# A change to a kernel

A Trainium2 kernel in raw Bass. Each change is traced through the code before it is run; then its result is given, and at the end why.

## The inputs

From the reference program:

~~~python
D_MODEL = 1024
BATCH = 1
SEQ = 256
DEPTH = 2
RET_HEAD_DIM = 128
RET_WIDTH = D_MODEL // 2
RET_HEADS = RET_WIDTH // RET_HEAD_DIM
HGRN_HEAD_DIM = 128
HGRN_WIDTH = D_MODEL - RET_WIDTH
HGRN_HEADS = HGRN_WIDTH // HGRN_HEAD_DIM
MIX_WIDTH = RET_WIDTH + HGRN_WIDTH
IN_WIDTHS = [RET_WIDTH] * 4 + [HGRN_WIDTH] * 5
IN_COLS = sum(IN_WIDTHS)
RET_CHUNK = 128
HGRN_CHUNK = 64
ROPE_BASE = 10000.0
N_EXPERTS = 16
CAPACITY_FACTOR = 2
EXPERT_FF = 1024
NORM_EPS = 1e-6
GRID_W = 64
CTX_LEN = 256
N_MIXERS = 2
N_POOL_GROUPS = 4
POOL_WINDOWS = (2, 4, 8, 16)
POOL_GROUP_DIM = D_MODEL // N_POOL_GROUPS
HEAD_DIM = 128
N_Q_HEADS = D_MODEL // HEAD_DIM
N_KV_HEADS = 2
Q_PER_KV = N_Q_HEADS // N_KV_HEADS
QKV_DIM = (N_Q_HEADS + 2 * N_KV_HEADS) * HEAD_DIM
ROPE_THETA = 10000.0
Q_BLOCK = 128
D_FF = 4 * D_MODEL
N_MOD = 6
EPS = 1e-6
N_POOL_LAYERS = (DEPTH + 1) // 2
N_ATTN_LAYERS = DEPTH // 2
_drawn_inputs = setup_inputs
def setup_inputs(seed=0):
    out = dict(first_inputs(seed))
    for name, value in second_inputs(seed + 1).items():
        if name != "x":
            out[name + "_2"] = value
    return out
def setup_inputs(seed=0):
    import zlib
    import numpy as np
    out = dict(_drawn_inputs(seed))
    spreads = {}
    factors = {'ret_norm_g': 3.622,
     'hgrn_norm_g': 3.33,
     'lower_bounds': 7.72,
     'norm2_g': 2.814,
     'final_norm_g': 2.946,
     'g_mix_pre_2': 3.313,
     'g_mlp_post_2': 2.847,
     'g_q_2': 8.0,
     'g_k_2': 8.0,
     'g_mix_post_2': 5.041,
     'pool_scale_2': 2.768}
    for name, (base, spread) in spreads.items():
        noise = np.random.default_rng([zlib.crc32(name.encode()), seed]).standard_normal(out[name].shape)
        drawn = base * np.exp(spread * noise) if base else spread * noise
        out[name] = __import__('jax').numpy.asarray(drawn.astype(out[name].dtype))
    for name, factor in factors.items():
        out[name] = (out[name] * factor).astype(out[name].dtype)
    return out
~~~

## The kernel

This version passes the check below. Parts that the changes do not touch are left out, as marked.

~~~python
from contextlib import ExitStack
import numpy as np
import concourse.bass as bass
from concourse import mybir
ALU = mybir.AluOpType
ACT = mybir.ActivationFunctionType
F32 = mybir.dt.float32
F32R = mybir.dt.float32r
BF16 = mybir.dt.bfloat16
U8 = mybir.dt.uint8
U32 = mybir.dt.uint32
AX = mybir.AxisListType
P = 128
D = 1024
KC = D // P
S = 256
NT = S // P
# ... lines 18 to 21 left out
NEXP = 16
# ... lines 23 to 28 left out
HEAD_SCALE = float(P) ** -0.5
WINDOWS = (2, 4, 8, 16)
GRID_W = 64
SLOT = 4096
RING1 = 6
RING2 = (2, 4)
LEVELS = (1, 2, 4, 8, 16, 32, 64)
# ... lines 36 to 45 left out
for _name, _w in (("ident", P), ("cos", NT * P), ("sin", NT * P), ("decay", H4 * 3 * P),
                  ("sel", 2), ("token", NT), ("delta", NEXP)):
# ... lines 48 to 50 left out
RQ, RK, RV, RG, HQ, HFF, HFB, HI, HG = range(9)
ADA = "ada"
def mixer_items():
# ... lines 54 to 59 stand in the diff
    es = ExitStack()
    at = [16512]
    here = {}
    def place(name, shape, dtype=F32, where=None):
        size = int(np.prod(shape[1:])) * (1 if dtype == U8 else 2 if dtype == BF16 else 4)
        offset = at[0] if where is None else here[where]
        here[name] = offset
        if where is None:
            at[0] += (size + 31) // 32 * 32
        return nc.alloc_sbuf_tensor_at(name, list(shape), dtype, offset=offset)
    ring = place("ring", [P, RING1, SLOT])
# ... lines 71 to 87 left out
    xs = place("xs", [P, NT, D])
    xT = place("xT", [P, KC, S])
# ... lines 90 to 149 left out
    w_low = place("w_low", [P, RING2[1], SLOT], F32R, where="ring")
# ... lines 151 to 153 left out
    w_high = place("w_high", [P, 2, SLOT], F32R)
# ... lines 155 to 165 left out
    q_sq = place("q_square", [P, NT, D], where="xs2")
# ... lines 167 to 170 left out
    q_raw = place("q_raw", [P, NT, D], where="x_full")
    oT = place("oT", [P, NQ, S], where="x_full")
    at[0] = here["x_full"] + NT * D * 4
    kv = place("kv", [P, 2 * NT, 2, 2 * P])
    at[0] = here["consts_sb"] + 4 * CONSTS["decay"][0]
# ... lines 176 to 181 stand in the diff
    def S_(name):
        if name not in sems:
            sems[name] = es.enter_context(nc.semaphore(name))
        return sems[name]
    landed = [S_(f"landed{i}") for i in range(RING1)]
    weights_used = S_("weights_used")
    bank_full = [S_(f"bank_full{i}") for i in range(8)]
    bank_free = [S_(f"bank_free{i}") for i in range(8)]
    def C(name, i=None, n=1):
        a, b = COLS[name]
        return col[:, a:b] if i is None else col[:, a + i:a + i + n]
# ... lines 193 to 195 left out
    ident = K("ident")
    items, count = {}, [0, [0] * RING1]
    def item(name, slot, dmas):
# ... lines 199 to 220 stand in the diff
                [("mix2", layer, n) for n in range(1 if layer == 0 else 5)]
                + [("mlp", layer, n) for n in range(16)]):
            item(name, order[n % RING2[layer]], 1)
    def wait_landed(pe, name):
        slot, _, value = items[name]
        pe.wait_ge(landed[slot], value)
        return ring[:, slot, :]
    filled, frees, where_is, read_by = [0] * 8, [0] * 8, {}, {}
    def take(pe, name, bank, readers=1):
        if frees[bank]:
            pe.wait_ge(bank_free[bank], frees[bank])
        frees[bank] += readers
        read_by[name] = (bank_free[bank], frees[bank])
        where_is[name] = (bank, None, None)
        return psum[bank]
# ... lines 236 to 240 left out
    def fill_and_release(ins, name, item_name):
        where_is[name] = (where_is[name][0], weights_used, items[item_name][1] + 1)
        ins.then_inc(weights_used, 1)
    def full(eng, name):
        bank, sem, value = where_is[name]
        eng.wait_ge(sem, value)
        return psum[bank]
    def freed(eng, name):
# ... lines 249 to 254 stand in the diff
        def __call__(self, op):
            def run(*args, **kw):
                assert self.mine != "none", "the instruction before signals nothing"
                if self.mine:
                    self.eng.wait_ge(*self.mine)
# ... lines 260 to 262 left out
        def then_inc(self, sem, n, value=None):
            self.ins.then_inc(sem, n)
            self.totals[id(sem)] = self.totals.get(id(sem), 0) + n
            self.mine = (sem, value or self.totals[id(sem)])
        def tick(self, _=None):
# ... lines 268 to 273 stand in the diff
    mlp_base = [items[("mlp", l, 0)][1] for l in range(DEPTH)]
    hid_done, out_done = [0, 4 * 8], [0, 8 * 8]
    block = es.enter_context(nc.Block())
    @block.tensor
    def _(pe):
        mm, turn = nc.tensor.matmul, nc.tensor.transpose
        turned = [None]
        def transposes(tag, src, ready, first=4):
            for t in range(NT):
                ready(t)
                for b in range(4):
                    bank = (first + b) % 8
                    ps = take(pe, (tag, b), bank) if t == 0 else psum[bank]
                    for c in (2 * b, 2 * b + 1):
                        at_ = (c % 2) * S + t * P
                        ins = turn(ps[:, at_:at_ + P], src(t)[:, c * P:(c + 1) * P], ident)
# ... lines 290 to 292 left out
        def wait_turned(c=KC - 1):
            freed(pe, (turned[0], c // 2))
        def rows_ready(name):
            seen = [0]
            def ready(t):
                seen[0] += 1
# ... lines 299 to 304 stand in the diff
                pe.wait_ge(S_("silu_c_ready"), 2)
            ps = take(pe, tag, 6)
            for k in range(2):
                for g in range(4):
                    ins = mm(ps[32 * g:32 * g + 32, :], cT[:, 2 * g + k, :], w[:, 2 * g + k, :],
                             start=k == 0, stop=k == 1)
            fill_and_release(ins, tag, l_item)
        def ada_columns(layer, n, tag):
            freed(pe, ("ada", layer, n))
            ps = take(pe, tag, 7)
            for j in range(4):
                ins = mm(ps[:, 2 * j:2 * j + 2], ada_s[:, j * P:(j + 1) * P], K("sel"),
# ... lines 317 to 320 left out
        for l in range(DEPTH):
            transposes(("x1", l), lambda t: xs[:, t, :], xs_ready)
            proj_bank = [0]
            def take_proj(name, readers=1):
# ... lines 325 to 355 stand in the diff
                        fill(ins, name)
            def turn_ret(i):
                pe.wait_ge(S_("rot_ready"), (2 * l + i) * NT + NT)
                for pair in range(2):
                    name = ("retT", l, i, pair)
                    ps = take(pe, name, 4 + 2 * i + pair)
                    for head in (2 * pair, 2 * pair + 1):
                        for t in range(NT):
                            at_ = (head % 2) * S + t * P
                            ins = turn(ps[:, at_:at_ + P], rot[:, i, t, head * P:(head + 1) * P],
# ... lines 366 to 378 left out
            def hgrn_same():
# ... lines 380 to 382 left out
                for t in range(2):
                    name = ("same", l, t)
                    ps = take(pe, name, 4 + t)
                    for j in range(H4):
                        head, tile = (4 * t + j) // 2, j % 2
                        part = slice(tile * P, (tile + 1) * P)
# ... lines 389 to 475 left out
            def late_columns(n):
                name = ("ada_c", l, "late")
                freed(pe, ("ada", l, n))
                if n == ADA_LATE[0]:
                    late_bank[0] = take(pe, name, 7)
                for j in range(4):
                    at_ = 8 * (n - ADA_EARLY) + 2 * j
                    ins = mm(late_bank[0][:, at_:at_ + 2], ada_s[:, j * P:(j + 1) * P], K("sel"),
                             start=True, stop=True)
                if n == ADA_LATE[-1]:
                    fill(ins, name)
            def mix_ready(t):
                freed(pe, ("ret_o", l, t))
                freed(pe, ("hgrn_o", l, t))
            transposes(("mix", l), lambda t: xs[:, t, :], mix_ready)
# ... lines 491 to 504 stand in the diff
                        fill(ins, name)
            late_ada(ADA_LATE[0])
            transposes(("x2", l), lambda t: xs[:, t, :], xs_ready)
# ... lines 508 to 510 left out
            ps = take(pe, name, 4)
# ... lines 512 to 527 left out
            for b in range(4):
                ps = take(pe, ("moe", l, b), b)
                mm(ps[:, :], zeros[:, :], zeros[:, :].unsqueeze(1).broadcast_to([P, 4, P]),
                   start=True, stop=False,
                   skip_group_check=True)
# ... lines 533 to 543 left out
            with pe.Fori(0, NEXP) as e:
# ... lines 545 to 558 left out
                for n in range(4):
                    sl, _, value = land[n]
                    pe.wait_ge(landed[sl], value + 32 * e)
                    w = ring[:, sl, :].rearrange("p (k a f) -> p k a f", k=2, a=2)
                    for k in range(2):
                        for g in range(4):
                            ins = mm(psum[4][32 * g:32 * g + 32, :], xeT[:, 2 * n + k, :],
                                     w[:, k, :, 256 * g:256 * (g + 1)],
                                     start=n == 0 and k == 0, stop=n == 3 and k == 1,
                                     skip_group_check=True)
                    ins.then_inc(weights_used, 1)
# ... lines 570 to 575 left out
                for n in range(2):
                    sl, _, value = land[4 + n]
                    pe.wait_ge(landed[sl], value + 16 * e)
# ... lines 579 to 585 left out
                    ins.then_inc(weights_used, 1)
                pe.wait_ge(S_("y_left_ready"), done + 1)
                pe.wait_ge(S_("y_right_ready"), done + 1)
                for half in range(2):
                    for t in range(NT):
                        ins = mm(psum[2 * half + t][:, :], GT[:, t * P:(t + 1) * P],
                                 Y[:, half * 512:(half + 1) * 512], start=False, stop=False,
                                 skip_group_check=True)
                ins.then_inc(S_("scattered"), 1)
        def post_rows(tag, n):
            for i in range(n):
                pe.wait_ge(S_("diag_ready"), rows_done[0] + 1)
                for half in range(2):
                    name = (tag, i, half)
                    ps = take(pe, name, 2 * (rows_done[0] % 2) + half)
                    ins = mm(ps[:, :], ones[:, :],
                             dg[:, 4 * half:4 * half + 4, :].rearrange("p a b -> p (a b)"),
                             start=True, stop=True)
# ... lines 604 to 614 stand in the diff
            first = [items[("mlp", l, n)][0] for n in range(4)]
            base_h, base_o = hid_done[l], out_done[l]
            h_high, h_low = mlp_parts[l]
            def parts(n, c):
                return [w.rearrange("p (c n) -> p c n", c=c)
                        for w in (w_high[:, n % 2, :], w_low[:, first[n], :])]
            pe.wait_ge(S_("x_split"), base_h // 32 * 2 + streams)
            with pe.Fori(0, 4) as i:
                for b in range(2):
                    pe.wait_ge(S_("w_split"), 4 * i + (16 * l + b + 1))
                    wh, wl = parts(b, KC)
                    for j in range(4):
                        k = 4 * b + j
                        pe.wait_ge(S_("relu_ready"), i * 8 + (base_h + k + 1))
                        for c in range(KC):
                            part = slice(j * P, (j + 1) * P)
# ... lines 631 to 635 left out
                        else:
                            ins.then_inc(weights_used, 1)
                for b in range(2):
                    pe.wait_ge(S_("w_split"), 4 * i + (16 * l + b + 3))
                    wh, wl = parts(2 + b, 4)
                    pe.wait_ge(S_("hidden_ready"), i * 8 + (base_h + 2 + 4 * (b + 1)))
                    for t in range(tiles):
                        for half in range(2):
                            k = (b * tiles + t) * 2 + half
                            pe.wait_ge(S_("out_added"), i * (4 * tiles) + (base_o + k + 5))
                            for c in range(4):
                                row = slice(t * P, (t + 1) * P)
                                part = slice(half * 512, (half + 1) * 512)
# ... lines 649 to 651 left out
                            if (t, half) == (tiles - 1, 1):
                                ins.then_inc(weights_used, 1)
# ... lines 654 to 693 left out
        def project(t, n, name, bank, it, last):
            w = wait_landed(pe, it).rearrange("p (c n) -> p c n", c=KC)
# ... lines 696 to 773 left out
        for t in range(NT):
            for n in range(2):
                it = ("mix2", 1, 3 + n)
                w = wait_landed(pe, it).rearrange("p (c n) -> p c n", c=KC)
# ... lines 778 to 791 left out
    def _(act):
        turn = InTurn(act, "act_step")
        raw = nc.scalar.activation
        f, step, free = turn(raw), turn.tick, turn.free
# ... lines 796 to 799 left out
        def norm_stats(tiles, ready, src, junk, width=D, first=0):
# ... lines 801 to 803 left out
            cols_ = slice(first, first + tiles)
            f(std[:, cols_], ssq[:, cols_], ACT.Sqrt, bias=eps[:, :],
              scale=1.0 / width).then_inc(S_("std_ready"), 1)
        def odd_chunks(tag, out, gain, shift=None):
            for b in (1, 3):
                ps = full(act, (tag, b))
                for c in (2 * b, 2 * b + 1):
                    kw = {} if shift is None else {"bias": shift(c)}
                    at_ = (c % 2) * S
                    ins = f(out(c), ps[:, at_:at_ + S], ACT.Identity, scale=gain(c), **kw)
# ... lines 814 to 819 stand in the diff
                      masks).then_inc(S_("masks"), 16)
        act.wait_ge(S_("ones_ready"), 1)
        act.wait_ge(S_("cols"), 16)
        expect("lower_shifted")
        f(lb[:, 2, :, :], lb[:, 2, :, :], ACT.Exp).then_inc(S_("lower_exp"), 1)
        for i, name in enumerate(("c", "c_ctx")):
            f(cT[:, :, i], C(name), ACT.Silu).then_inc(S_("silu_c_ready"), 1)
        def x_tile_ready(l):
            def ready(t):
                if l == 0:
                    act.wait_ge(S_("x_landed"), 16)
                else:
                    for half in range(2):
                        freed(act, ("moe", l - 1, 2 * half + t))
# ... lines 834 to 840 stand in the diff
                    ps = full(act, name)
                    part = slice(2 * pair, 2 * pair + 2)
# ... lines 843 to 848 stand in the diff
                    step(f(hf[:, d, head, :], hf[:, d, head, :], ACT.Identity,
                           scale=lb[:, 1, l, head:head + 1], bias=lb[:, 0, l, head:head + 1]))
                    ins = f(hk[:, d, head, :], hk[:, d, head, :], ACT.Identity,
                            scale=lb[:, 2, l, head:head + 1])
                    if head < H4 - 1:
                        step(ins)
                ins.then_inc(S_("forget_ready"), 1)
                for pair in range(2):
                    name = ("retT", l, d, pair)
                    ps = full(act, name)
                    free(f(retT[:, d, 2 * pair:2 * pair + 2, :],
                           ps[:, :].rearrange("p (a t) -> p a t", a=2), ACT.Copy), name)
            for pair in range(2):
                name = ("proj", l, HQ, pair)
# ... lines 863 to 868 stand in the diff
                ps = full(act, name)
                free(f(AD[:, 4 * t:4 * t + 4, :], ps[:, :].rearrange("p (a t) -> p a t", a=4),
                       ACT.Copy), name)
            where = {RV: ret_v, HI: hg_v, RG: ret_gate, HG: hg_gate}
            u, ada_n = 0, 0
            for n, kind in enumerate(mixer_items()):
                if kind == ADA:
                    name = ("ada", l, ada_n)
                    ps = full(act, name)
                    free(f(ada_s[:, :], ps[:, :], ACT.Copy), name)
                    ada_n += 1
                elif kind in where:
                    for t in range(NT):
                        name = ("proj", l, kind, t)
                        ps = full(act, name)
                        func = ACT.Silu if kind in (RG, HG) else ACT.Copy
                        free(f(where[kind][:, t, :], ps[:, :], func), name)
                        for _ in range(2):
                            if units[u][0] == P:
                                name = ("unit", l, u)
                                ps = full(act, name)
                                free(f(AO[:, units[u][1], :, :],
# ... lines 891 to 896 stand in the diff
                        ps = full(act, name)
                        f(sq[:, t, :], ps[:, :], ACT.Square).then_inc(S_("ret_sq_ready"), 1)
                    for t in range(NT):
                        name = ("hgrn_o", l, t)
                        ps = full(act, name)
                        step(f(xs[:, t, W4:D], ps[:, :], ACT.Square,
                               accum_out=ssq[:, t:t + 1]))
                    f(std[:, 0:NT], ssq[:, 0:NT], ACT.Sqrt, bias=eps[:, :],
                      scale=1.0 / W4).then_inc(S_("std_ready"), 1)
                    expect("ret_sum_ready")
                    f(rstat[:, 1, :, :], rstat[:, 0, :, :], ACT.Sqrt, bias=eps[:, :],
# ... lines 908 to 914 stand in the diff
            def ada_row(n):
                name = ("ada", l, n)
                ps = full(act, name)
                free(f(ada_s[:, :], ps[:, :], ACT.Copy), name)
            for t in range(NT):
                norm_stats(1, lambda _, t=t: out_ready(t), lambda _, t=t: h[:, t, :],
                           lambda _, t=t: xs[:, t, :], first=t)
            ada_row(ADA_LATE[0])
            odd_chunks(("x2", l), lambda c: xT[:, c, :], lambda c: C("norm2_g", KC * l + c))
# ... lines 924 to 934 left out
            with act.Fori(0, NEXP) as e:
# ... lines 936 to 938 left out
                raw(GT[:, :], psum[5][:, 0:S], ACT.Copy).then_inc(S_("gate_T_ready"), 1)
                act.wait_ge(weights_used, 6 * e + (moe_base[l] + 4))
                raw(silu_g[:, :], psum[4][:, 0:256], ACT.Silu).then_inc(S_("silu_g_ready"), 1)
                act.wait_ge(S_("hid_T_full"), done + 1)
                raw(hidT[:, :, :], psum[6][:, 0:S].rearrange("p (a b) -> p a b", a=2),
                  ACT.Copy).then_inc(S_("hid_T_ready"), 1)
                act.wait_ge(weights_used, 6 * e + (moe_base[l] + 6))
                raw(Y[:, 0:512], psum[5][:, :], ACT.Copy).then_inc(S_("y_left_ready"), 1)
# ... lines 947 to 954 left out
        def pre_norm(first, tiles=NT):
            norm_stats(tiles, next_rows, lambda t: x4[:, first + t, :],
                       lambda t: xs2[:, first + t, :], first=first)
        def post_norm(first, tiles=NT, ready=lambda t: expect("ys_ready")):
# ... lines 959 to 964 left out
        def mlp(l, T):
            base_h, base_i = hid_done[l], mlp_base[l]
            def high(i, n):
                slot, number, value = items[("mlp", l, n % 4)]
                shift = n // 4
                act.wait_ge(landed[slot], per_item[l] * (i + shift) + value)
                act.wait_ge(weights_used, 4 * (i + shift) + (number - 1))
                raw(w_high[:, n % 2, :], ring[:, slot, :],
                    ACT.Copy).then_inc(S_("w_high_ready"), 1)
            def relus(i, b, units):
                for j in units:
                    if j < 3:
                        act.wait_ge(S_("hidden_full"), 6 * i + (24 * l + 3 * b + j + 1))
                    else:
                        act.wait_ge(weights_used, 4 * i + (base_i + b + 1))
# ... lines 980 to 1036 left out
        for t in range(NT):
# ... lines 1038 to 1047 left out
            f(qst[:, 1, heads], qst[:, 0, heads], ACT.Sqrt, bias=eps[:, :],
              scale=1.0 / P).then_inc(S_("q_std_ready"), 1)
        for t in range(2 * NT):
# ... lines 1051 to 1056 left out
            f(kst[:, 1, heads], kst[:, 0, heads], ACT.Sqrt, bias=eps[:, :],
              scale=1.0 / P).then_inc(S_("k_std_ready"), 1)
# ... lines 1059 to 1092 left out
    def _(dve):
        turn = InTurn(dve, "dve_step")
        tick, step, free = turn.tick, turn.tick, turn.free
        v = nc.vector
        tt, ts, stt = turn(v.tensor_tensor), turn(v.tensor_scalar), turn(v.scalar_tensor_tensor)
# ... lines 1098 to 1104 left out
        def normalise(tiles, src, out, signal, first=0):
# ... lines 1106 to 1110 left out
        def even_chunks(tag, out, gain, shift=None):
            for b in (0, 2):
                ps = full(dve, (tag, b))
                for c in (2 * b, 2 * b + 1):
                    at_ = (c % 2) * S
                    if shift is None:
                        ins = ts(out(c), ps[:, at_:at_ + S], gain(c), None, ALU.mult)
                    else:
                        ins = ts(out(c), ps[:, at_:at_ + S], gain(c), shift(c), ALU.mult,
                                 ALU.add)
# ... lines 1121 to 1126 stand in the diff
        tt(lb[:, 2, :, :], low, lb[:, 0, 0:1, :].broadcast_to([P, DEPTH, H4]),
           ALU.subtract).then_inc(S_("lower_shifted"), 1)
        expect("lower_exp")
        step(tt(lb[:, 0, 0, :], lb[:, 2, 0, :], lb[:, 2, 1, :], ALU.add))
        step(reciprocal(lb[:, 0, 1, :], lb[:, 0, 0, :]))
        step(tt(lb[:, 1, :, :], lb[:, 2, :, :], lb[:, 0, 1:2, :].broadcast_to([P, DEPTH, H4]),
                ALU.mult))
        step(tt(lb[:, 0, 1, :], lb[:, 1, 0, :], lb[:, 1, 1, :], ALU.add))
        tick(tt(lb[:, 0, 0, :], lb[:, 1, 0, :], lb[:, 1, 0, :], ALU.subtract))
        step(tt(lb[:, 0, 1, :], lb[:, 0, 1, :], lb[:, 1, 0, :], ALU.subtract))
        step(ts(lb[:, 1, :, :], lb[:, 0, :, :], -1.0, 1.0, ALU.mult, ALU.add))
        ts(lb[:, 2, :, :], lb[:, 1, :, :], HEAD_SCALE, None,
           ALU.mult).then_inc(S_("lower_ready"), 1)
        dve.wait_ge(S_("masks"), 16)
        copy(mask[:, :, :, :].rearrange("p a b c -> p (a b c)"),
             AD[:, :, :].rearrange("p a b -> p (a b)")[:, 0:len(LEVELS) * P]).then_inc(
            S_("masks_ready"), 1)
# ... lines 1144 to 1150 stand in the diff
            for i, kind in enumerate((RQ, RK)):
                for t in range(NT):
                    name = ("proj", l, kind, t)
# ... lines 1154 to 1156 left out
                    tick(tt(rope_t[:, 0, :].rearrange("p (h d) -> p h d", h=H4), rows_,
                            cos[:, t, :].unsqueeze(1).broadcast_to([P, H4, P]), ALU.mult))
                    for b in range(2):
                        ins = tt(rope_t[:, 1, :].rearrange("p (h b d) -> p h b d", h=H4, b=2)
                                 [:, :, b, :], halves[:, :, 1 - b, :],
                                 sin[:, t, b, :].unsqueeze(1).broadcast_to([P, H4, 64]), ALU.mult)
                        if b == 0:
                            tick(ins)
# ... lines 1165 to 1170 stand in the diff
            decay = K("decay").rearrange("p (h c) -> p h c", h=H4)
            for head in range(H4):
                name = ("ret_s", l, head)
                ps = full(dve, name)
                tick(tt(RS_[:, 0, head, :], ps[:, 0:S], decay[:, head, P:3 * P], ALU.mult))
                free(tt(RS_[:, 1, head, :], ps[:, S:2 * S], decay[:, head, 0:2 * P], ALU.mult),
# ... lines 1177 to 1179 left out
            def prepare(u):
                m, d = units[u]
                q_half, k_half = (1, 0) if d == 0 else (0, 1)
                if m > 1:
                    if u == 2:
                        expect("kdec_ready")
                    if m == P:
                        part = slice(k_half * P, (k_half + 1) * P)
# ... lines 1188 to 1193 left out
                if m == P:
                    part = slice(q_half * P, (q_half + 1) * P)
# ... lines 1196 to 1247 left out
            for kind in mixer_items()[5:]:
# ... lines 1249 to 1256 left out
                if kind == HG:
# ... lines 1258 to 1274 left out
                    step(reciprocal(rstat[:, 2, :, :], rstat[:, 1, :, :]))
                    for t in range(NT):
                        freed(dve, ("proj", l, RG, t))
                        gate = ret_gate[:, t, :].rearrange("p (h d) -> p h d", h=H4)
                        step(tt(gate, gate, rstat[:, 2, t, :].unsqueeze(2)
                                .broadcast_to([P, H4, P]), ALU.mult))
                        name = ("ret_o", l, t)
                        free(tt(xs[:, t, 0:W4], psum[where_is[name][0]][:, :],
# ... lines 1283 to 1289 stand in the diff
                    ps = full(dve, name)
                    part = slice(n * 512, (n + 1) * 512)
                    free(tt(h[:, t, part], h[:, t, part], ps[:, :], ALU.add), name)
                if t:
                    normalise(1, lambda _: h[:, t - 1, :], lambda _: xs[:, t - 1, :],
                              "xs_ready", first=t - 1)
            normalise(1, lambda _: h[:, NT - 1, :], lambda _: xs[:, NT - 1, :], "xs_ready",
                      first=NT - 1)
            ada_bias(ADA_EARLY - 1)
            even_chunks(("x2", l), lambda c: xT[:, c, :], lambda c: C("norm2_g", KC * l + c))
# ... lines 1300 to 1314 left out
            for r in range(CAP // 8):
                part = slice(8 * r, 8 * r + 8)
# ... lines 1317 to 1333 left out
            if l == DEPTH - 1:
                for l2 in range(DEPTH):
                    for which, pre in enumerate(("g_mix_pre", "g_mlp_pre")):
                        for s in range(2):
                            at_ = (3 * which + 1) * KC
# ... lines 1339 to 1358 left out
            with dve.Fori(0, NEXP) as e:
# ... lines 1360 to 1367 left out
                dve.wait_ge(weights_used, 6 * e + (moe_base[l] + 4))
                nc.vector.tensor_tensor(hidE[:, :], silu_g[:, :], psum[4][:, 256:512],
                   ALU.mult).then_inc(S_("hid_e_ready"), 1)
                dve.wait_ge(weights_used, 6 * e + (moe_base[l] + 6))
                nc.vector.tensor_copy(Y[:, 512:D], psum[6][:, :]).then_inc(S_("y_right_ready"), 1)
            dve.wait_ge(S_("scattered"), (l + 1) * NEXP + 1)
# ... lines 1374 to 1384 left out
        def normalise_x4(first, tiles=NT):
# ... lines 1386 to 1391 left out
        def add_branch(tag, i, row, first, tiles=NT):
# ... lines 1393 to 1422 left out
        def mlp(l, streams, after):
# ... lines 1424 to 1427 left out
            def low(i, n):
                slot = items[("mlp", l, n % 4)][0]
                dve.wait_ge(S_("w_high_ready"), 4 * i + (16 * l + n + 1))
                vector.tensor_tensor(w_low[:, slot, :], ring[:, slot, :],
                                     w_high[:, n % 2, :].bitcast(F32),
                                     ALU.subtract).then_inc(S_("w_split"), 1)
            def squares(i, b, units):
                if 0 in units:
                    dve.wait_ge(weights_used, 4 * i + (base_i - 1 + b))
                for j in units:
# ... lines 1438 to 1444 left out
                    vector.tensor_tensor(h_low[:, b, j, 0:T], q,
                                         h_high[:, b, j, 0:T].bitcast(F32),
                                         ALU.subtract).then_inc(S_("hidden_ready"), 1)
            def sums(i, b, some):
                for t in some:
                    for half in range(2):
                        k = (b * tiles + t) * 2 + half
                        if (t, half) == (tiles - 1, 1):
                            dve.wait_ge(weights_used, 4 * i + (base_i + 3 + b))
# ... lines 1454 to 1603 left out
    def _(pool):
        g = nc.gpsimd
        turn = InTurn(pool, "pool_step")
        g.memset(ones[:, :], 1.0)
        g.memset(zeros[:, :], 0.0).then_inc(S_("gate_T_full"), 1)
# ... lines 1609 to 1616 stand in the diff
        pool.wait_ge(S_("spread_ready"), 2 * DEPTH)
        g.dma_start(gfin[:, :], final_g.partition_broadcast(P)).then_inc(S_("final_g_landed"), 16)
        for b in range(4):
            freed(pool, ("moe", DEPTH - 1, b))
# ... lines 1621 to 1630 left out
        tt = turn(g.tensor_tensor)
        def diagonal(l, which, s, post):
            at_ = (3 * which + 2) * KC
# ... lines 1634 to 1638 left out
        def clear_sums(tiles, added):
            pool.wait_ge(S_("x4_ready"), added)
            turn(g.memset)(ys[:, 0:tiles, :], 0.0).then_inc(S_("ys_cleared"), 1)
# ... lines 1642 to 1645 left out
        slot, _, value = items[("mix2", 0, 0)]
        pool.wait_ge(landed[slot], value)
        w = ring[:, slot, 0:2048].rearrange("p (g k e) -> p g k e", g=4, k=2)
        scale = rows[:, 2, :].rearrange("p (g e) -> p g e", g=4)
# ... lines 1650 to 1666 left out
    def _(sp):
        sp.dma_start(h[:, :, :], x.rearrange("(t p) d -> p t d", p=P)).then_inc(
            S_("x_landed"), 16)
        def load(name, depth, sources, view):
            slot, number, _ = items[name]
            if number >= depth:
                sp.wait_ge(weights_used, number - depth + 1)
            for out_, src in zip(view(ring[:, slot, :]), sources):
                sp.dma_start(out_, src).then_inc(landed[slot], 16)
        def chunked(w):
            return [w.rearrange("(c p) n -> p c n", p=P)]
        def eight(slot_):
# ... lines 1679 to 1681 left out
        for l in range(DEPTH):
            ada_n = 0
            for n, kind in enumerate(mixer_items()):
                if kind == ADA:
                    src = w_ada[l, :, ada_n * 512:(ada_n + 1) * 512]
# ... lines 1687 to 1697 stand in the diff
                    sp.wait_ge(weights_used, 6 * e + (number - RING1 + 1))
                    if n < 4:
                        dst = ring[:, slot, :].rearrange("p (k a f) -> p k a f", k=2, a=2)
                        for a, w in enumerate((w_gate, w_up)):
                            src = w[l, bass.ds(e, 1), 2 * n * P:2 * (n + 1) * P, :]
                            sp.dma_start(dst[:, :, a, :],
                                         src.rearrange("o (k p) f -> p (o k) f", p=P)).then_inc(
                                landed[slot], 16)
                    else:
                        src = w_down[l, bass.ds(e, 1), :, :].rearrange(
                            "o (g two p) d -> two p (o g) d", two=2, p=P)[n - 4]
                        sp.dma_start(ring[:, slot, :].rearrange("p (g d) -> p g d", g=4),
# ... lines 1710 to 1716 stand in the diff
                    load(("mix2", 1, n), (2, 2, 3)[n],
                         chunked(w_qkv[:, n * 512:(n + 1) * 512]), eight)
                for n in range(2):
                    load(("mix2", 1, 3 + n), RING2[l], chunked(w_o[:, n * 512:(n + 1) * 512]),
                         eight)
            with sp.Fori(0, 4) as i:
                for n in range(4):
                    slot, number, _ = items[("mlp", l, n)]
                    sp.wait_ge(weights_used, 4 * i + (number - RING2[l] + 1))
                    if n < 2:
                        src = w_mlp_in[l, :, bass.ds(i * 1024 + n * 512, 512)]
                        sp.dma_start(eight(ring[:, slot, :])[0],
                                     src.rearrange("(c p) n -> p c n", p=P)).then_inc(
                            landed[slot], 16)
                    else:
                        src = w_mlp_out[l, bass.ds(i * 1024 + (n - 2) * 512, 512), :]
                        sp.dma_start(four(ring[:, slot, :])[0],
                                     src.rearrange("(c p) n -> p c n", p=P)).then_inc(
# ... lines 1735 to 1742 left out
def shape_constants():
    f = np.float32
    tok = np.arange(S)
    half = P // 2
# ... lines 1747 to 1815 left out
~~~

## The check

Each version is built for the chip and then run in the instruction-level simulator with its race detector on. The run must end, and the outputs must be finite and agree with the reference within bounds. A version can fail by a data race, a semaphore race, a deadlock, NaN or inf, wrong values, a read of memory that it has not written, or a refusal by the build. The simulator fills memory that was never written with NaN and refuses most reads of bytes that still belong to an earlier tile.

## Change 1, to the kernel above

~~~diff
--- before.py
+++ after.py
@@ -54,6 +54,8 @@
     return [RQ, RK, HFF, HFB, HQ, RV, ADA, HI, ADA, ADA, RG, ADA, ADA, HG, ADA, ADA]
 ADA_EARLY, ADA_ALL = mixer_items().count(ADA), 12
 ADA_LATE = range(ADA_EARLY, ADA_ALL)
+SPLIT = [n for n, kind in enumerate(mixer_items()) if kind != ADA]
+SPLITS, BY_VECTOR = len(SPLIT) + 2, 5
 def build_program(nc, x, cols, w_in, w_out, w_router, w_gate, w_up, w_down, final_g, ctx_x, w_ada,
                   w_pool, pool_scale, w_qkv, g_qk, w_o, w_mlp_in, w_mlp_out, consts, masks,
                   bands, rope2, out):
@@ -176,6 +178,8 @@
     kT2 = place("kT2", [P, NKV, 2 * S])
     rope_c = place("rope2_sb", [P, 2, NT, P])
     assert at[0] <= here["consts_sb"] + 4 * CONSTS["decay"][1]
+    xs_high = place("xs_high", [P, NT, KC, P], F32R, where="xs")
+    xT_low = place("xT_low", [P, KC, S], F32R, where="xT")
     mlp_parts = ((h_high0, h_low0), (h_high1, h_low1))
     psum = [es.enter_context(nc.psum_tensor(f"bank{i}", [P, 512], F32)) for i in range(8)]
     sems = {}
@@ -199,22 +203,17 @@
         count[1][slot] += 16 * dmas
         items[name] = (slot, count[0], count[1][slot])
         count[0] += 1
-    slot = 0
     for layer in range(DEPTH):
-        for n, kind in enumerate(mixer_items()):
-            item(("mix", layer, n), slot, 1)
-            slot = (slot + 1) % RING1
-        for n in range(2):
-            item(("w_out", layer, n), slot, 1)
-            slot = (slot + 1) % RING1
-        for n in ADA_LATE:
-            item(("late", layer, n), slot, 1)
-            slot = (slot + 1) % RING1
-        for e in range(NEXP):
-            for n in range(6):
-                item(("moe", layer, e, n), slot, 2 if n < 4 else 1)
-                slot = (slot + 1) % RING1
-    assert slot == 4
+        order = ((0, 1, 2, 3), (2, 3, 0, 1))[layer]
+        slots = [order[n % 4] for n in range(len(mixer_items()) + 2)]
+        order = [order[(len(slots) + n) % 4] for n in range(4)] + [4, 5]
+        slots += [order[n % 6] for n in range(len(ADA_LATE) + 6 * NEXP)]
+        names = ([("mix", layer, n) for n in range(len(mixer_items()))]
+                 + [("w_out", layer, n) for n in range(2)]
+                 + [("late", layer, n) for n in ADA_LATE]
+                 + [("moe", layer, e, n) for e in range(NEXP) for n in range(6)])
+        for name, slot in zip(names, slots):
+            item(name, slot, 2 if name[0] == "moe" and name[3] < 4 else 1)
     for layer in range(DEPTH):
         order = ((0, 1), (1, 0, 2, 3))[layer]
         for n, name in enumerate(
@@ -249,6 +248,12 @@
         eng.wait_ge(*read_by[name])
     def free(ins, name):
         ins.then_inc(bank_free[where_is[name][0]], 1)
+    def split_item(l, j):
+        return items[("mix", l, SPLIT[j]) if j < len(SPLIT) else ("w_out", l, j - len(SPLIT))]
+    def split_half(l, j, half):
+        slot, part = split_item(l, j)[0], slice(half * SLOT // 2, (half + 1) * SLOT // 2)
+        return (ring[:, slot, part], w_high[:, (SPLITS * l + j) % 2, part],
+                w_low[:, slot, part])
     class InTurn:
         def __init__(self, eng, step_name):
             self.eng, self.step, self.mine, self.totals = eng, S_(step_name), None, {}
@@ -268,6 +273,12 @@
             self.then_inc(self.step, 1)
         def free(self, _, name):
             self.then_inc(read_by[name][0], 1, read_by[name][1])
+    def low_item(subtract, eng, l, j):
+        by = "split_by_vector" if j < BY_VECTOR else "split_by_pool"
+        for half in range(2):
+            eng.wait_ge(S_("mix_high_ready"), 2 * (SPLITS * l + j) + half + 1)
+            whole, high, low = split_half(l, j, half)
+            subtract(low, whole, high.bitcast(F32), ALU.subtract).then_inc(S_(by), 1)
     units = [(m, d) for m in LEVELS for d in range(2)] + [(P, 0), (P, 1)]
     moe_base = [items[("moe", l, 0, 0)][1] for l in range(DEPTH)]
     per_item = [16 * 4 // r for r in RING2]
@@ -299,6 +310,11 @@
                 pe.wait_ge(S_(name), seen[0])
             return ready
         xs_ready, xs2_ready = rows_ready("xs_ready"), rows_ready("xs2_ready")
+        def product(ps, left, right, first, last):
+            (lh, ll), (rh, rl) = left, right
+            mm(ps, lh, rh, start=first, stop=False, skip_group_check=True)
+            mm(ps, lh, rl, start=False, stop=False, skip_group_check=True)
+            return mm(ps, ll, rh, start=False, stop=last, skip_group_check=True)
         def ada_item(layer, l_item, n, tag):
             w = wait_landed(pe, l_item).rearrange("p (c n) -> p c n", c=KC)
             if n == 0 and layer == 0:
@@ -325,31 +341,49 @@
                 b = proj_bank[0]
                 proj_bank[0] = (b + 1) % 4
                 return take(pe, name, b, readers)
+            def wait_split(j, c, conversion=None):
+                if conversion is not None and c % 2 == 0:
+                    pe.wait_ge(S_("mix_x_split"), 4 * (2 * l + conversion) + c // 2 + 1)
+                if c % 4:
+                    return
+                if j < BY_VECTOR:
+                    pe.wait_ge(S_("split_by_vector"), 2 * (BY_VECTOR * l + j) + c // 4 + 1)
+                else:
+                    pe.wait_ge(S_("split_by_pool"),
+                               2 * ((SPLITS - BY_VECTOR) * l + j - BY_VECTOR) + c // 4 + 1)
+            def split_parts(j):
+                slot = split_item(l, j)[0]
+                return [w.rearrange("p (c n) -> p c n", c=KC)
+                        for w in (w_high[:, (SPLITS * l + j) % 2, :], w_low[:, slot, :])]
+            def rows_times(ps, t, j, conversion):
+                wh, wl = split_parts(j)
+                for c in range(KC):
+                    wait_split(j, c, conversion)
+                    ins = product(ps[:, :], (xs_high[:, t, c, :], xT_low[:, c, t * P:(t + 1) * P]),
+                                  (wh[:, c, :], wl[:, c, :]), c == 0, c == KC - 1)
+                return ins
             def project_rows(n, kind, t):
                 it = ("mix", l, n)
-                w = wait_landed(pe, it).rearrange("p (c n) -> p c n", c=KC)
                 name = ("proj", l, kind, t)
-                ps = take_proj(name)
-                for c in range(KC):
-                    if n == 0 and t == 0:
-                        wait_turned(c)
-                    ins = mm(ps[:, :], xT[:, c, t * P:(t + 1) * P], w[:, c, :], start=c == 0,
-                             stop=c == KC - 1)
+                ins = rows_times(take_proj(name), t, SPLIT.index(n), 0 if (n, t) == (0, 0) else None)
                 if t == NT - 1:
                     fill_and_release(ins, name, it)
                 else:
                     fill(ins, name)
             def project_features(n, kind):
                 it = ("mix", l, n)
-                w = wait_landed(pe, it).rearrange("p (c n) -> p c n", c=KC)
+                wh, wl = split_parts(SPLIT.index(n))
                 for pair in range(2):
                     name = ("proj", l, kind, pair)
                     ps = take_proj(name)
                     for head in (2 * pair, 2 * pair + 1):
+                        part = slice(head * P, (head + 1) * P)
                         for c in range(KC):
-                            ins = mm(ps[:, (head % 2) * S:(head % 2 + 1) * S],
-                                     w[:, c, head * P:(head + 1) * P], xT[:, c, :],
-                                     start=c == 0, stop=c == KC - 1)
+                            wait_split(SPLIT.index(n), c)
+                            ins = product(ps[:, (head % 2) * S:(head % 2 + 1) * S],
+                                          (wh[:, c, part], wl[:, c, part]),
+                                          (xs_high[:, :, c, :], xT_low[:, c, :]),
+                                          c == 0, c == KC - 1)
                     if pair == 1:
                         fill_and_release(ins, name, it)
                     else:
@@ -491,14 +525,9 @@
             for t in range(NT):
                 for n in range(2):
                     it = ("w_out", l, n)
-                    w = wait_landed(pe, it).rearrange("p (c n) -> p c n", c=KC)
                     name = ("w_out", l, n, t)
-                    ps = take(pe, name, 2 * n + t)
-                    for c in range(KC):
-                        if n == 0 and t == 0:
-                            wait_turned(c)
-                        ins = mm(ps[:, :], xT[:, c, t * P:(t + 1) * P], w[:, c, :],
-                                 start=c == 0, stop=c == KC - 1)
+                    ins = rows_times(take(pe, name, 2 * n + t), t, len(SPLIT) + n,
+                                     1 if (n, t) == (0, 0) else None)
                     if t == NT - 1:
                         fill_and_release(ins, name, it)
                     else:
@@ -604,11 +633,6 @@
                     fill(ins, name)
                 rows_done[0] += 1
         rows_done = [0]
-        def product(ps, left, right, first, last):
-            (lh, ll), (rh, rl) = left, right
-            mm(ps, lh, rh, start=first, stop=False, skip_group_check=True)
-            mm(ps, lh, rl, start=False, stop=False, skip_group_check=True)
-            return mm(ps, ll, rh, start=False, stop=last, skip_group_check=True)
         def mlp(l, streams):
             T = streams * S
             tiles = streams * NT
@@ -814,6 +838,27 @@
                     if c % 2 == 0:
                         step(ins)
                 free(ins, (tag, b))
+        def high_chunks(tag, gain):
+            for b in (1, 3):
+                ps = full(act, (tag, b))
+                for c in (2 * b, 2 * b + 1):
+                    at_ = (c % 2) * S
+                    step(f(xT[:, c, :], ps[:, at_:at_ + S], ACT.Identity, scale=gain(c)))
+                    ins = f(xs_high[:, :, c, :],
+                            ps[:, at_:at_ + S].rearrange("p (t n) -> p t n", t=NT),
+                            ACT.Identity, scale=gain(c))
+                    if c % 2 == 0:
+                        step(ins)
+                free(ins, (tag, b))
+        def high_item(l, j):
+            slot, _, value = split_item(l, j)
+            before = split_item(l, j - 2)[1] + 1 if j >= 2 else items[("mix", l, 0)][1]
+            if before:
+                act.wait_ge(weights_used, before)
+            act.wait_ge(landed[slot], value)
+            for half in range(2):
+                whole, high, _ = split_half(l, j, half)
+                f(high, whole, ACT.Copy).then_inc(S_("mix_high_ready"), 1)
         act.dma_start(ident_all[:, :], consts).then_inc(S_("consts"), 16)
         act.dma_start(col[:, :], cols).then_inc(S_("cols"), 16)
         act.dma_start(AD[:, :, :].rearrange("p a b -> p (a b)")[:, 0:len(LEVELS) * P],
@@ -834,7 +879,10 @@
             return ready
         for l in range(DEPTH):
             norm_stats(NT, x_tile_ready(l), lambda t: h[:, t, :], lambda t: xs[:, t, :])
-            odd_chunks(("x1", l), lambda c: xT[:, c, :], lambda c: C("norm1_g", KC * l + c))
+            high_item(l, 0)
+            high_chunks(("x1", l), lambda c: C("norm1_g", KC * l + c))
+            for j in (1, 2, 3):
+                high_item(l, j)
             for d, kind in enumerate((HFF, HFB)):
                 for pair in range(2):
                     name = ("proj", l, kind, pair)
@@ -843,6 +891,7 @@
                     z = ps[:, :].rearrange("p (a t) -> p a t", a=2)
                     step(f(hf[:, d, part, :], z, ACT.Sigmoid))
                     free(f(hk[:, d, part, :], z, ACT.Sigmoid, scale=-1.0), name)
+                high_item(l, 4 + d)
                 if l == 0 and d == 0:
                     expect("lower_ready")
                 for head in range(H4):
@@ -863,6 +912,7 @@
                 ps = full(act, name)
                 free(f(hq[:, 2 * pair:2 * pair + 2, :],
                        ps[:, :].rearrange("p (a t) -> p a t", a=2), ACT.Silu), name)
+            high_item(l, 6)
             act.wait_ge(S_("masks_ready"), 1)
             for t in range(2):
                 name = ("same", l, t)
@@ -891,6 +941,8 @@
                                        ps[:, :].rearrange("p (a t) -> p a t", a=H4),
                                        ACT.Copy), name)
                             u += 1
+                    if kind != HG:
+                        high_item(l, SPLIT.index(n) + 2)
                 if kind == HG:
                     for t in range(NT):
                         name = ("ret_o", l, t)
@@ -908,7 +960,8 @@
                       scale=1.0 / P).then_inc(S_("ret_std_ready"), 1)
             def mix_gain(c):
                 return C("ret_g", H4 * l + c) if c < H4 else C("hgrn_g", H4 * l + c - H4)
-            odd_chunks(("mix", l), lambda c: xT[:, c, :], mix_gain)
+            high_item(l, SPLITS - 1)
+            high_chunks(("mix", l), mix_gain)
             def out_ready(t):
                 for n in range(2):
                     freed(act, ("w_out", l, n, t))
@@ -1121,6 +1174,26 @@
                     if c % 2 == 0:
                         tick(ins)
                 free(ins, (tag, b))
+        def split_chunks(tag, gain):
+            for b in (0, 1, 2, 3):
+                if b % 2 == 0:
+                    ps = full(dve, (tag, b))
+                    for c in (2 * b, 2 * b + 1):
+                        at_ = (c % 2) * S
+                        tick(ts(xT[:, c, :], ps[:, at_:at_ + S], gain(c), None, ALU.mult))
+                        ins = ts(xs_high[:, :, c, :],
+                                 ps[:, at_:at_ + S].rearrange("p (t n) -> p t n", t=NT),
+                                 gain(c), None, ALU.mult)
+                        if c % 2 == 0:
+                            tick(ins)
+                    free(ins, (tag, b))
+                else:
+                    freed(dve, (tag, b))
+                part = slice(2 * b, 2 * b + 2)
+                high = xs_high[:, :, part, :].bitcast(F32).rearrange("p t c n -> p c t n")
+                tt(xT_low[:, part, :].rearrange("p c (t n) -> p c t n", t=NT),
+                   xT[:, part, :].rearrange("p c (t n) -> p c t n", t=NT), high,
+                   ALU.subtract).then_inc(S_("mix_x_split"), 1)
         dve.wait_ge(S_("cols"), 16)
         low = C("lower").rearrange("p (l h) -> p l h", l=DEPTH)
         step(tt(lb[:, 0, 0, :], low[:, 0, :], low[:, 1, :], ALU.max))
@@ -1144,7 +1217,9 @@
         dve.wait_ge(S_("x_landed"), 16)
         for l in range(DEPTH):
             normalise(NT, lambda t: h[:, t, :], lambda t: xs[:, t, :], "xs_ready")
-            even_chunks(("x1", l), lambda c: xT[:, c, :], lambda c: C("norm1_g", KC * l + c))
+            low_item(tt, dve, l, 0)
+            split_chunks(("x1", l), lambda c: C("norm1_g", KC * l + c))
+            low_item(tt, dve, l, 1)
             dve.wait_ge(S_("consts"), 16)
             cos = K("cos").rearrange("p (t d) -> p t d", t=NT)
             sin = K("sin").rearrange("p (t b d) -> p t b d", t=NT, b=2)
@@ -1165,6 +1240,8 @@
                     free(ins, name)
                     tt(rot[:, i, t, :], rope_t[:, 0, :], rope_t[:, 1, :],
                        ALU.add).then_inc(S_("rot_ready"), 1)
+                low_item(tt, dve, l, 2 + i)
+            low_item(tt, dve, l, 4)
             expect("forget_ready", 2)
             tt(hx[:, 0, :, :], hk[:, 0, :, :], hk[:, 1, :, :],
                ALU.add).then_inc(S_("k_sum_ready"), 1)
@@ -1283,7 +1360,7 @@
                                 ret_gate[:, t, :], ALU.mult), name)
             def mix_gain(c):
                 return C("ret_g", H4 * l + c) if c < H4 else C("hgrn_g", H4 * l + c - H4)
-            even_chunks(("mix", l), lambda c: xT[:, c, :], mix_gain)
+            split_chunks(("mix", l), mix_gain)
             for t in range(NT):
                 for n in range(2):
                     name = ("w_out", l, n, t)
@@ -1609,8 +1686,11 @@
         g.memset(eps[:, :], EPS).then_inc(S_("scattered"), 1)
         g.memset(cT[:, :, :], 0.0).then_inc(S_("ones_ready"), 1)
         for l in range(DEPTH):
+            low_item(turn(g.tensor_tensor), pool, l, BY_VECTOR)
             freed(pool, ("ret_s", l, H4 - 1))
             g.memset(kdec[:, :, :, :], 0.0).then_inc(S_("kdec_ready"), 1)
+            for j in range(BY_VECTOR + 1, SPLITS):
+                low_item(turn(g.tensor_tensor), pool, l, j)
             freed(pool, ("w_out", l, 0, 0))
             g.dma_start(wr[:, :, :], w_router[l].rearrange("(c p) e -> p c e", p=P)).then_inc(
                 S_("router_landed"), 16)
@@ -1687,11 +1767,12 @@
                     ada_n += 1
                 else:
                     src = w_in[l, :, kind * 512:(kind + 1) * 512]
-                load(("mix", l, n), RING1, chunked(src), eight)
+                load(("mix", l, n), 5 if l and n < 4 else 4, chunked(src), eight)
             for n in range(2):
-                load(("w_out", l, n), RING1, chunked(w_out[l, :, n * 512:(n + 1) * 512]), eight)
+                load(("w_out", l, n), 4, chunked(w_out[l, :, n * 512:(n + 1) * 512]), eight)
             for n in ADA_LATE:
-                load(("late", l, n), RING1, chunked(w_ada[l, :, n * 512:(n + 1) * 512]), eight)
+                load(("late", l, n), 5 if n == ADA_LATE[4] else 4,
+                     chunked(w_ada[l, :, n * 512:(n + 1) * 512]), eight)
             with sp.Fori(0, NEXP) as e:
                 for n in range(6):
                     slot, number, _ = items[("moe", l, 0, n)]
@@ -1710,7 +1791,7 @@
                                      src).then_inc(landed[slot], 16)
         for l in range(DEPTH):
             if l == 0:
-                load(("mix2", 0, 0), RING2[l], [w_pool.rearrange("g (k p) e -> p (g k) e", p=P)],
+                load(("mix2", 0, 0), 5, [w_pool.rearrange("g (k p) e -> p (g k) e", p=P)],
                      lambda s_: [s_[:, 0:2048].rearrange("p (c e) -> p c e", c=8)])
             else:
                 for n in range(3):
~~~

### Trace

**Step 1. Hunks in order.**
- `SPLIT`, `SPLITS`, `BY_VECTOR`: index constants.
- `xs_high`, `xT_low`: F32R views over `xs` and `xT`.
- Item table: mixer and w_out items use ring slots 0-3 only; late and moe items use six.
- `split_item`, `split_half`, `low_item`: `w_high` (two buffers), `w_low` (over `ring`), semaphores `mix_high_ready`, `split_by_vector`, `split_by_pool`.
- PE: `product` moves up; `wait_split`, `split_parts`, `rows_times` replace `wait_landed`/`wait_turned` for projections and w_out.
- ACT: `high_chunks` and `high_item` at several places. DVE: `split_chunks`, `low_item` 0-4. Pool: `low_item` 5-10.
- SP: depths RING1 become 4 or 5, and mix2 0 gets 5.

**Step 2. Constants.** `mixer_items()` by index: 0 RQ, 1 RK, 2 HFF, 3 HFB, 4 HQ, 5 RV, 6 ADA, 7 HI, 8 ADA, 9 ADA, 10 RG, 11 ADA, 12 ADA, 13 HG, 14 ADA, 15 ADA. So `SPLIT` = [0,1,2,3,4,5,7,10,13], `SPLITS` = 11, `ADA_EARLY` = 7, and there are five late items. A layer has 16+2+5+96 = 119 items, as before, so `mlp_base` keeps its values.

**Step 3. Slots against depths.** In layer 0, item n < 18 has slot n % 4. Late numbers 18-22 get slots 2,3,0,1,4, and each expert gets 5,2,3,0,1,4. Number 18 (slot 2) follows number 14, a distance of 4. Number 22 with depth 5 waits for `weights_used` 18, which is after both w_out items. Layer 1 number 119 has slot 2, last used by number 114, a distance of 5; numbers 120-122 likewise. Number 238 (mix2 0, slot 0) follows 233, again 5. Moe waits `number - RING1 + 1`, with a period of six slots. All reuse distances agree.

**Step 4. Semaphore counts.** ACT calls `high_item` for j = 0; 1,2,3; 4,5; 6; then 7 at n=5, 8 at n=7, 9 at n=10; then 10. That is in order, two increments each, matching `2 * (SPLITS * l + j) + half + 1`. DVE does 0,1,2,3,4 and Pool 5..10, matching PE's counts. One half is 2048 columns, chunks c 0-3, matching `c // 4`. `mix_x_split` gains four per conversion, matching `4 * (2 * l + conversion) + c // 2 + 1`. The counts hold.

**Step 5. Does writing `xs_high` hit transposes still reading `xs`?** Chunk c of `xs_high` covers `xs[:, t, c*P:(c+1)*P]` for both t, and `full` on bank b = c // 2 follows the second tile's transposes of those same chunks. PE may still be reading later chunks, which are other bytes. After w_out, ACT's junk write to `xs[:, 0, :]` follows `freed(act, ("w_out", l, n, t))` for t=0, while PE's t=1 reads `xs_high[:, 1, c, :]`. These are disjoint. For odd banks DVE waits `freed(dve, (tag, b))`, which ACT signals on its last write; `InTurn` orders the earlier ones.

**Step 6. Operand rules.** The subtract in `split_chunks` reads `high` with three free dimensions (steps 128, 1024, 1). The Trainium skill gives the two-tensor VectorE form three 3-D patterns, with the partition count held separately, so this fits. All products take F32R on both sides. The moving operand `xs_high[:, :, c, :]` is [P,2,128] into 256 columns, like the zeros matmul with [P,4,P] into 512. The subtract over `ring` and `w_low` is exactly in place.

**Step 7. Can the waits of ACT, SP and PE close a cycle? First trips.** `high_item(0, 2)` waits `weights_used` 1, after RQ. RQ needs low 0 and the four conversions, all reachable. `high_item(0, 3)` needs RK used, which needs low 1, and DVE does that right after `split_chunks`. j=4 sits after HFF's sigmoids, and HFF needs low 2. j=5 waits for HFB, which needs low 3. j=6 waits for HQ, which needs low 4. These advance.

**Step 8. j=7, issued by ACT after RV (n=5).** It is item n=10, slot 2. SP loads it at `weights_used` >= 10-4+1 = 7, so the ADA at item 6 must be used. `ada_item` does `take(pe, tag, 6)`. That is the first ADA on bank 6 in this layer, and bank 6's earlier visible readers (the x1 transposes, retT) have been served by ACT and DVE. So item 6 can run and j=7 gets its data.

**Step 9. j=8, issued by ACT after HI (n=7).** The line is `if kind != HG: high_item(l, SPLIT.index(n) + 2)`. `SPLIT.index(7)` = 6, so j=8 is item 13, slot 1. `high_item` does `act.wait_ge(landed[slot], value)`.

SP's load of number 13 now has depth 4: `sp.wait_ge(weights_used, number - depth + 1)` waits for 10. Ten increments need items 0..9, so the second ADA of the pair, item 9, must have been multiplied.

Item 9 enters `ada_item` and does `ps = take(pe, tag, 6)`. `take` waits `bank_free[6]` for all earlier readers, including the reader of item 8, which also used bank 6. That reader is ACT: `free(f(ada_s[:, :], ps[:, :], ACT.Copy), name)` in the `kind == ADA` branch, reached by ACT at n=8. But ACT is still at n=7, inside `high_item(0, 8)`.

**Step 10. Does anything break the circle?** ACT (n=7) waits for the landing of item 13; SP waits for item 9's use; PE waits for the free of item 8's bank; that free is a later ACT instruction. ACT's stream is in program order. `weights_used` cannot be raised by a later item first, since `fill_and_release` expects item number + 1, and PE issues items in that order. No other engine frees the ada name in the printed lines; `ada_columns` waits for that same free. With the old depth 6, item 13 would have needed only item 7, and ACT had no landing wait at this place. The same shape recurs at j=9: item 16 needs `weights_used` 13, so item 12 must be used, whose `take` needs ACT's copy of item 11 at n=11, after the wait at n=10.

**Step 11. Earlier faults?** Lines 151-153, which fix where `w_high` lies, are left out; the depths and `before` fit a place over slots 4 and 5. Pool waits for `ret_s` before low 6, and PE's order there is left out. Neither gives a visible fault before step 9.

**Step 12. Weighing.** Counts, aliases and operand forms hold up. The cycle of steps 9-10 occurs in layer 0 on every schedule, since it rests only on program order and fixed semaphore thresholds. The forecast is a hang with ACT, SP and PE waiting on each other.

Verdict before the run: it deadlocks (chance of passing: 5 in 100).

### Result

The version deadlocked.

~~~text
DeadlockException: Deadlock detected!
simulate(): machine quiescent with 5 timeline(s) still parked — deadlock:
  Core 0: SP waits for PE, PE waits for ACT, ACT waits for SP.
  The program has branches, so an instruction said to be still to come may never run.
  Core 0: SP is stuck at I-8237 (DMACopy, kernel.py:1755): weights_used (Sem106) is 9 and must be >= 10. PE I-871 (Matmult, kernel.py:325) would add 1, but comes 13 instructions after I-857, where PE is stuck; 62 more instructions would add to it.
  Core 0: PE is stuck at I-857 (EventSemaphore, just before kernel.py:332): bank_free6 (Sem121) is 4 and must be >= 5. ACT I-4641 (Activation, kernel.py:265) would add 1, but comes 4 instructions after I-4635, where ACT is stuck; 39 more instructions would add to it.
  Core 0: ACT is stuck at I-4635 (EventSemaphore, just before kernel.py:265): landed1 (Sem101) is 48 and must be >= 64. SP I-8237 (DMACopy, kernel.py:1755) would add 16, but SP is stuck at it; 15 more instructions would add to it.
  Core 0: DVE is stuck at I-6097 (EventSemaphore, just before kernel.py:265): bank_full7 (Sem114) is 4 and must be >= 5. PE I-861 (Matmult, kernel.py:332) would add 1, but comes 4 instructions after I-857, where PE is stuck; 30 more instructions would add to it.
  Core 0: PL is stuck at I-8099 (EventSemaphore, just before kernel.py:265): mix_high_ready (Sem168) is 16 and must be >= 17. ACT I-4636 (Activation, kernel.py:265) would add 1, but comes 1 instruction after I-4635, where ACT is stuck; 27 more instructions would add to it.
~~~

## Trying a fix

Steps 9 and 10 found it: `landed1` 48 of 64 is ACT's item 13, `weights_used` 9 of 10 SP's load, `bank_free6` 4 of 5 PE awaiting ACT's copy of item 8. `high_item` 8 and 9 must follow the copies of items 9 and 12.

~~~diff
--- before.py
+++ after.py
@@ -928,4 +928,6 @@
                     free(f(ada_s[:, :], ps[:, :], ACT.Copy), name)
                     ada_n += 1
+                    if ada_n in (3, 5):
+                        high_item(l, SPLIT.index(n + 1) + 1)
                 elif kind in where:
                     for t in range(NT):
@@ -942,5 +944,5 @@
                                        ACT.Copy), name)
                             u += 1
-                    if kind != HG:
+                    if kind == RV:
                         high_item(l, SPLIT.index(n) + 2)
                 if kind == HG:
~~~

ACT now splits item 13 after copying item 9 and item 16 after copying item 12, so `weights_used` 10 and 13 need nothing later from ACT. The order stays 7, 8, 9, 10, with 22 increments of `mix_high_ready` per layer, and each split precedes its product. Layer 1 repeats this. The left-out place of `w_high`, the rounding of the split and later hazards in the first conversion-to-expert passage remain risks, since the hang hid everything behind it. Chance of passing: 77 in 100.

The patched version passed the check.

The pass confirms that the circle is gone and that none of the forecast's risks showed, though no chip ran the patched version. It cures the fault by moving the conversions of item 13, the last split mixer item, and item 16, the first w_out item, later in ACT's stream. The try's "must follow the copies of items 9 and 12" is too strong: the waits reach back only to ACT's copies of items 8 and 11. The two hunks were tested only together.

## Why change 1 failed

The deciding rule comes from the code: each engine passes its waits in program order, so a wait must not depend on a release that stands later in the same stream. Before the change ACT had no landing wait among these copies, and SP's depth of 6 asked for earlier items. The thresholds are fixed in the program, so a chip would hang too; that was not run.

The trace in hindsight. The trace's forecast of a hang was right. Steps 9 and 10 decided it.

Step 9 named the wrong wait on PE. The message puts PE just before kernel.py:332, four instructions ahead of the matmul that would raise `bank_full7`, and bank 7 is filled by the matmul of `ada_columns`. PE therefore stands at `freed(pe, ("ada", layer, n))` for item 8 and has not reached item 9's `take(pe, tag, 6)`. Both wait for the same copy by ACT, so the circle is unchanged.

Step 8 rested on visible readers of bank 6 only. The printed x1, retT and ADA items 6 and 8 give four, but PE waits for a count of five, so an unprinted `take` of bank 6 exists. The result settles the step: `mix_high_ready` at 16 shows that j=7 was converted. Step 10's order of items on PE also rested partly on unprinted calls; the message bears it out.

Step 11 guessed at the place of `w_high` and at PE's order around `ret_s`. Pool waits for the first half of j=8, so it has passed its `ret_s` wait and finished j=5 to j=7, which settles the latter for layer 0; the pass gives no sign against the former.

The second cycle, j=9 at n=10, was not reached in the failing run. The patched version does not have it, since j=9 now follows ACT's copy of item 12.

To carry over. When a change adds a wait for a loaded buffer to an engine that also releases something, such as PSUM banks, or shortens the load depth behind such a wait, compute which item's use the load waits for. Then check that this use needs nothing that the waiting engine releases only after the wait.
